# A change to a kernel

A Trainium2 kernel in Tile. Each change is traced through the code before it is run; then its result is given, and at the end why.

## The inputs

From the reference program:

~~~python
D_MODEL = 1024
BATCH = 1
SEQ = 256
DEPTH = 2
DEC_BATCH = 8
DEC_SEQ = 1
PAST_LEN = 2048
PAGE_SIZE = 128
MIX_WIDTH = D_MODEL
N_MIXERS = 4
GW = MIX_WIDTH // N_MIXERS
HEAD_DIM = 64
NH = GW // HEAD_DIM
LORA_W = 32
LORA_A = 32
LORA_G = 64
RWKV_COLS = 3 * GW + LORA_W + LORA_A + LORA_G
RWKV_SPLITS = [GW, 2 * GW, 3 * GW, 3 * GW + LORA_W, 3 * GW + LORA_W + LORA_A]
RWKV_GN_EPS = 64e-5
HGRN_COLS = 4 * GW
SSM_STATE = 128
SSM_GROUPS = 2
HEADS_PER_GROUP = NH // SSM_GROUPS
CONV_WIDTH = 4
SSM_CONV_CH = GW + 2 * SSM_GROUPS * SSM_STATE
SSM_COLS = GW + SSM_CONV_CH + NH
MLSTM_COLS = 3 * GW + 2 * NH + GW
MLSTM_SPLITS = [GW, 2 * GW, 3 * GW, 3 * GW + NH, 3 * GW + 2 * NH]
IN_COLS = RWKV_COLS + HGRN_COLS + SSM_COLS + MLSTM_COLS
GROUP_SPLITS = [RWKV_COLS, RWKV_COLS + HGRN_COLS, RWKV_COLS + HGRN_COLS + SSM_COLS]
CHUNK = 64
N_MEM = 256
XATTN_HEADS = 4
XATTN_HEAD_DIM = D_MODEL // XATTN_HEADS
D_FF = 4 * D_MODEL
NORM_EPS = 1e-6
f32 = jnp.float32
~~~

The reference program's inputs, by name, type and shape:

~~~text
x_prompt: float32 [1, 256, 1024]
x_sample: float32 [8, 1, 1024]
state_rwkv_wkv: float32 [2, 8, 4, 64, 64]
state_rwkv_shift: float32 [2, 8, 896]
state_hgrn: float32 [2, 8, 4, 64, 64]
state_ssm: float32 [2, 8, 4, 64, 128]
state_ssm_conv: float32 [2, 8, 3, 768]
state_mlstm_C: float32 [2, 8, 4, 64, 64]
state_mlstm_n: float32 [2, 8, 4, 64]
state_mlstm_m: float32 [2, 8, 4]
cache_mem_k: float32 [2, 8, 256, 4, 256]
cache_mem_v: float32 [2, 8, 256, 4, 256]
mem_prompt: float32 [1, 256, 1024]
norm_mix_g: float32 [2, 1024]
w_in: float32 [2, 1024, 3980]
w_out: float32 [2, 1024, 1024]
rwkv_mu: float32 [2, 896]
rwkv_w0: float32 [2, 256]
rwkv_w_up: float32 [2, 32, 256]
rwkv_a0: float32 [2, 256]
rwkv_a_up: float32 [2, 32, 256]
rwkv_g_up: float32 [2, 64, 256]
rwkv_k_k: float32 [2, 256]
rwkv_k_a: float32 [2, 256]
rwkv_r_k: float32 [2, 4, 64]
rwkv_ln_g: float32 [2, 256]
rwkv_ln_b: float32 [2, 256]
hgrn_lb_logits: float32 [2, 256]
hgrn_norm_g: float32 [2, 256]
ssm_conv_w: float32 [2, 4, 768]
ssm_conv_b: float32 [2, 768]
ssm_dt_bias: float32 [2, 4]
ssm_A_log: float32 [2, 4]
ssm_D: float32 [2, 4]
ssm_norm_g: float32 [2, 256]
mlstm_i_bias: float32 [2, 4]
mlstm_f_bias: float32 [2, 4]
mlstm_norm_g: float32 [2, 256]
norm_x_g: float32 [2, 1024]
norm_mem_g: float32 [2, 1024]
xattn_wq: float32 [2, 1024, 1024]
xattn_wk: float32 [2, 1024, 1024]
xattn_wv: float32 [2, 1024, 1024]
xattn_wo: float32 [2, 1024, 1024]
norm_ff_g: float32 [2, 1024]
ff_w1: float32 [2, 1024, 4096]
ff_w2: float32 [2, 4096, 1024]
final_norm_g: float32 [1024]
~~~

## The kernel

This version passes the check below. Parts that the changes do not touch are left out, as marked.

~~~python
from contextlib import ExitStack, contextmanager
import numpy as np
import concourse.bass as bass
import concourse.tile as tile
from concourse import mybir
F32 = mybir.dt.float32
F32R = mybir.dt.float32r
U32 = mybir.dt.uint32
AF = mybir.ActivationFunctionType
ALU = mybir.AluOpType
AX = mybir.AxisListType
DEPTH, DM, TP, NB, NT = 2, 1024, 256, 8, 264
KT = DM // 128
EPS = 1e-6
GN_EPS = 64e-5
WARM = 11
WB = (4, 3)
LATER = 600
HEAD = 8
SUMS_LATER = 45
FINISH_LATER = 40
PACE = (0.85, 0.85)
XPACE = 0.6
ORDER = (1, 0, 3, 2)
DECAY = float(np.exp(-0.5))
C_RW, C_HG, C_SS, C_ML = 0, 896, 1920, 2948
def build_consts():
    p = np.arange(128)
    cols, off, n = [], {}, 0
    def add(name, a):
        nonlocal n
        a = np.asarray(a, np.float32).reshape(128, -1)
        off[name] = (n, a.shape[1])
        n += a.shape[1]
        cols.append(a)
    add("ident", np.eye(128))
    add("blk64", (p[:, None] // 64) == (p[None] // 64))
    t64 = np.arange(64)
    s64 = (p % 64)[:, None]
    add("msi", np.concatenate([t64[None] > s64, t64[None] >= s64], 1))
    add("mh", np.stack([(p // 32) % 2 == 0, (p // 32) % 2 == 1], 1))
    t32 = np.arange(32)
    s32 = (p % 32)[:, None]
    add("id32", t32[None] == s32)
    for w in (1, 2, 4, 8, 16):
        add(f"inv{w}", ((t32[None] // w) % 2 == 1) & (s32 // w == t32[None] // w - 1))
    add("h0", t64[None] == s64)
    for w in (1, 4, 16):
        for d in (1, 2, 3):
            t = (np.arange(0, 64, 4 * w)[:, None] + np.arange(d * w, 4 * w)).reshape(-1)
            add(f"h{w}{d}", s64 // w == t[None] // w - d)
    add("mneg", np.where(p[None] >= p[:, None], 0.0, -1e30))
    add("pick", (p % 32)[:, None] == np.arange(4)[None])
    add("eye8", np.broadcast_to(np.eye(8), (128, 8, 8)))
    add("nsc", np.where(p < 32, -2.0, np.where(p < 64, 0.0, -1.0)))
    add("sgn", np.where(p >= 64, -1.0, 1.0))
    return np.ascontiguousarray(np.concatenate(cols, 1)), off
CONSTS, COFF = build_consts()
def body(tc, A, O, depth=DEPTH):
    nc = tc.nc
    V, S, P, PE = nc.vector, nc.scalar, nc.gpsimd, nc.tensor
    root = ExitStack()
    S.preload_act_table_set("natural_log_exp_and_others")
    def pool(name, bufs=1, space=None, stack=root):
        kw = dict(space=space) if space else {}
        return stack.enter_context(tc.tile_pool(name=name, bufs=bufs, **kw))
    cpool = pool("const")
# ... lines 68 to 73 left out
    def act(out, in_, func, **kw):
        return S.activation(out, in_, func, **kw)
    def tt(out, a, b, op):
        return V.tensor_tensor(out, a, b, op=op)
    def mul(out, a, b):
        return tt(out, a, b, ALU.mult)
    def add(out, a, b):
        return tt(out, a, b, ALU.add)
    def sub(out, a, b):
        return tt(out, a, b, ALU.subtract)
    def pmul(out, a, b):
        return P.tensor_tensor(out, a, b, op=ALU.mult)
    def padd(out, a, b):
        return P.tensor_tensor(out, a, b, op=ALU.add)
    def stt(out, a, s, b, op0, op1, **kw):
        return V.scalar_tensor_tensor(out, in0=a, scalar=s, in1=b, op0=op0, op1=op1, **kw)
    def tsc(out, a, s1, s2, op0, op1):
        return V.tensor_scalar(out, a, s1, s2, op0=op0, op1=op1)
    NBUF = {"X": 8, "G": 8, "J": 12, "R": 13, "B": 9, "a1": 6, "b1": 4, "d1": 4, "ah": 4, "bh": 4, "st": 2, "stmp": 2, "m": 3}
    PBUF = {"pd": 2, "pa": 2, "pb": 2, "pc": 2}
    def T(tag, shape, name, dt=F32):
        return wk.tile(list(shape), dt, tag=tag, name=name, bufs=NBUF[tag])
    def psum(tag, shape, name="pm"):
        return psp.tile(list(shape), F32, tag=tag, name=name, bufs=PBUF[tag])
    def tiny(shape, name, bufs=1):
        return wk.tile(shape, F32, tag=name, name=name, bufs=bufs)
    class Stream:
        def __init__(self, big, one, half, ps):
            self.big, self.one, self.half, self.ps = big, one, half, ps
        def s2(self, name, shape=(128, 2, NT)):
            return T(self.big, shape, name)
        def s1(self, shape, name):
            return T(self.one, shape, name)
        def h5(self, shape, name):
            return T(self.half, shape, name)
        def pst(self, shape, name="pm"):
            return psum(self.ps, shape, name)
        def headsum(self, src):
            out = []
            for j in range(2):
                ps = self.pst([128, NT])
                PE.matmul(ps, lhsT=blk64, rhs=src[:, j], start=True, stop=True)
                out.append(ps)
            return out
    SA, SB, SC = Stream("R", "a1", "ah", "pa"), Stream("B", "b1", "bh", "pb"), Stream("X", "d1", None, "pc")
    def st_(name, shape=(128, 16, 64)):
        return T("st", shape, name)
    def stmp(shape=(128, 16, 64), dt=F32):
        return T("stmp", shape, "stmp", dt)
    def f32(ap):
        return ap.bitcast(F32)
    xTt = xpool.tile([128, KT, NT], F32, name="xT")
    pvt = [cpool.tile([128, NPV + 21], F32, name=f"pv{l}") for l in range(depth)]
    nc.sync.dma_start(xTt[:, 0:2], A["x"][:, 0:2])
    nc.sync.dma_start(pvt[0][:, 0:NPV], A["pv"][0])
    raw0 = wpool.tile([128, 8, 128], F32, tag="raw", name="raw", bufs=WB[0])
# ... lines 130 to 134 left out
    cst = cpool.tile([128, CONSTS.shape[1]], F32, name="cst")
    ones = cpool.tile([128, 128], F32, name="ones")
    epst = cpool.tile([128, 2], F32, name="epst")
    P.memset(ones, 1.0)
    for _ in range(WARM):
        ps = psum("pc", [128, 128], "warm")
        PE.matmul(ps, lhsT=ones, rhs=ones, start=True, stop=True)
# ... lines 142 to 144 left out
    def C(name):
        o, n = COFF[name]
        return cst[:, o:o + n]
    ident, blk64 = C("ident"), C("blk64")
    pickt = cpool.tile([36, 4], F32R, name="pickt")
    pick2 = cpool.tile([36, 2, 128], F32R, name="pick2")
    pick = lambda h: pickt[:, h:h + 1].to_broadcast([36, 128])
    HS = [slice(0, 64), slice(64, 128)]
    PVL = [{nm: pvt[l][:, o:o + n] for nm, (o, n) in POFF.items()} for l in range(depth)]
    def derive(l):
        pv, d, o = pvt[l], PVL[l], [NPV]
        def ex(n, pv=pv, o=o):
            o[0] += n
            return pv[:, o[0] - n:o[0]]
# ... lines 159 to 166 left out
        if l == 0:
            V.memset(d["lb"], 0.0)
            V.memset(d["olb"], 1.0)
        else:
            mx, e0, e1 = (tiny([128, 2], nm) for nm in ("lbmx", "lbe0", "lbe1"))
            tt(mx, d["lb0"], d["lb1"], ALU.max)
# ... lines 173 to 183 left out
    def split(src, h, lo):
        S.copy(h, src)
        sub(lo, src, f32(h))
    def split_g(src, g, h, lo):
        act(h, src, AF.Copy, scale=g)
        stt(lo, src, g, f32(h), ALU.mult, ALU.subtract)
    def pairs(tags, name, n, dt=F32, w=NT):
        ts_ = [T(tags[i % len(tags)], [128, 2, w], name, dt) for i in range(n // 2)]
        return [ts_[k // 2][:, k % 2] for k in range(n)]
    class Norm:
        def __init__(self, g, split_out=True):
            self.g, self.split_out = g, split_out
            self.acc = spool.tile([128, NT], F32, tag="nacc", name="nacc", bufs=1)
            if split_out:
                self.h, self.l = pairs("X", "xh", KT, F32R), pairs("X", "xl", KT, F32R)
        def feed(self, k):
            if self.split_out:
                split_g(xT[k], self.g[:, k:k + 1], self.h[k], self.l[k])
            self.square(k)
        def square(self, k):
            if k == 0:
                act(self.acc, xT[k], AF.Square)
            else:
                sq = spool.tile([128, NT], F32, tag="nsq", name="nsq", bufs=1)
                act(sq, xT[k], AF.Square)
                padd(self.acc, self.acc, sq)
        def finish(self, last=None):
            ps = psum("pc", [128, NT], "pc")
            PE.matmul(ps, lhsT=ones, rhs=self.acc, start=True, stop=last is None)
            if last is not None:
                sq = spool.tile([128, NT], F32, tag="nsq", name="nsq", bufs=1)
                act(sq, xT[last], AF.Square)
                PE.matmul(ps, lhsT=ones, rhs=sq, start=False, stop=True)
            r = spool.tile([128, NT], F32, tag="rstd", name="rstd", bufs=2)
            act(r, ps, AF.Ln, scale=1.0 / DM, bias=eps_c)
            act(r, r, AF.Exp, scale=-0.5)
            return r
    def load_w(src, raw=None):
        if raw is None:
            raw = wpool.tile([128, 8, 128], F32, tag="raw", name="raw", bufs=WB[0])
            nc.sync.dma_start(raw, src)
        ws = []
        for i in (0, 4):
            wh = wpool.tile([128, 4, 128], F32R, tag="wh", name="wh", bufs=WB[1])
            wl = wpool.tile([128, 4, 128], F32R, tag="wl", name="wl", bufs=WB[1])
            split(raw[:, i:i + 4], wh, wl)
            ws.append((wh, wl))
        return ws
    def dense(srcs, h, lo, evac, m, ready=(), tag="pd"):
        ps = psum(tag, [128, NT], tag)[:, 0:h[0].shape[-1]]
        n = 8 * len(srcs)
        for i, src in enumerate(srcs):
            ws = ready or load_w(src)
            for k in range(8):
                wh, wl = ws[k // 4][0][:, k % 4], ws[k // 4][1][:, k % 4]
                x, y = h[i * 8 + k], lo[i * 8 + k]
                PE.matmul(ps, lhsT=wh, rhs=x, start=i * 8 + k == 0, stop=False)
                PE.matmul(ps, lhsT=wh, rhs=y, start=False, stop=False)
                PE.matmul(ps, lhsT=wl, rhs=x, start=False, stop=i * 8 + k == n - 1)
        evac(m, ps)
    def dense_half(src, h, lo, evac):
        for q in range(4):
            ws = load_w(src[q])
            for c in range(2):
                ps = psum("pd", [128, NT], "pd")
                for k in range(4):
                    wh, wl = ws[c][0][:, k], ws[c][1][:, k]
                    PE.matmul(ps, lhsT=wh, rhs=h[k], start=k == 0, stop=False)
                    PE.matmul(ps, lhsT=wh, rhs=lo[k], start=False, stop=False)
                    PE.matmul(ps, lhsT=wl, rhs=h[k], start=False, stop=k == 3)
                evac(2 * q + c, ps)
                yield
    @contextmanager
    def later(n):
        tc.cur_priority += n
        yield
        tc.cur_priority -= n
    def bounce(S_, vec, n, name):
        w = vec.shape[1] * 16
        ps = S_.pst([128, 128])
        PE.transpose(ps[0:w, :], vec.rearrange("p v b j -> p (v b j)"), ident)
        sb = spool.tile([128, 128], F32, tag="bsb", name="bsb", bufs=2)
        S.copy(sb[0:w], ps[0:w])
        sc = dram.tile([n, 8, 2, 128], F32, name=name)
        nc.sync.dma_start(sc.rearrange("v b j c -> (v b j) c"), sb[0:w])
        return sc
    def heads_in(dst, sc, v0, nv):
        src = sc[v0:v0 + nv].rearrange("v b j (h c) -> (b j h) v c", h=2)
        for q in range(4):
            nc.sync.dma_start(dst[q * 32:(q + 1) * 32], src)
    def quarter_in(dst, sc, v0, nv):
        src = sc[v0:v0 + nv].rearrange("v b j (h q i) -> q (b j h) v i", h=2, q=4)
        for q in range(4):
            nc.sync.dma_start(dst[q * 32:(q + 1) * 32], src[q])
    def state_dot(ps, St, cols):
        for j in range(2):
            for b in range(NB):
                for hs in HS:
                    PE.matmul(ps[hs, j, b], lhsT=St[hs, j * 8 + b, :], rhs=cols(hs, j, b), start=True, stop=True)
    def spread(pst, rows, n):
        ps = pst([128, 2, n, NB])
        for j in range(2):
            PE.matmul(ps[:, j], lhsT=f32(pick2[0:4, j]), rhs=rows, start=True, stop=True)
        gb = tiny([128, 2, n, NB], f"gb{n}")
        S.copy(gb, ps)
        return [gb[:, :, i] for i in range(n)]
    VS = slice(TP, NT)
    pending = []
    def sigmoid_(t, in_, scale=-1.0):
        act(t, in_, AF.Exp, scale=scale)
        act(t, t, AF.Ln, bias=1.0)
        act(t, t, AF.Exp, scale=-1.0)
    mixes = {}
    def mixed(i, t):
        h, lo = T("G", [128, 2, NT], "mh", F32R), T("G", [128, 2, NT], "ml", F32R)
        split(t, h, lo)
        mixes[i] = (h, lo)
    def turned(pst, src):
        ps = pst([128, 2, 256])
        for c in range(2):
            for j in range(2):
                PE.transpose(ps[:, c, j * 128:j * 128 + 128], src[:, j, c * 128:c * 128 + 128], ident)
        return ps
    def rwkv(l, pv, PR):
        s2, s1, h5, pst, headsum = SA.s2, SA.s1, SA.h5, SA.pst, SA.headsum
        sho = tiny([128, 7, 9], "sho")
        SHT = tiny([128, 7, 8], "SHT")
        nc.sync.dma_start(SHT, A["shift"][l])
        lw = wk.tile([128, 256], F32, tag="lw", name="lw", bufs=1)
        nc.sync.dma_start(lw, A["lora"][l])
        SWT = st_("SWT")
        nc.sync.dma_start(SWT, A["wkvT"][l])
        def mix(i, dst):
            src = PR[i // 2][:, i % 2]
            t1 = s1([128, NT], "t1")
            act(t1, src[:, 1:265], AF.Copy, scale=pv["omu"][:, i:i + 1])
            mu = pv["rwkv_mu"][:, i:i + 1]
            stt(dst[:, 0:TP], src[:, 0:TP], mu, t1[:, 0:TP], ALU.mult, ALU.add)
            stt(dst[:, TP:NT], SHT[:, i], mu, t1[:, TP:NT], ALU.mult, ALU.add)
            P.tensor_copy(sho[:, i], src[:, 256:265])
        lo = s1([128, NT], "lo")
        mix(6, lo)
        LT = s1([128, NT], "LT")
# ... lines 327 to 331 left out
        for m, (i, dst) in enumerate(((2, k[:, 0]), (3, k[:, 1]), (0, r[:, 0]), (1, r[:, 1]), (4, v[:, 0]), (5, v[:, 1]))):
# ... lines 333 to 355 left out
        for j, ps in enumerate(headsum(nrm)):
# ... lines 357 to 374 left out
        FA = tiny([128, 2, 4], "FA")
# ... lines 376 to 392 left out
        PE.matmul(psd, lhsT=blk64, rhs=pq, start=True, stop=True)
        psr = pst([128, 2, 8, 2])
        state_dot(psr, SWT, lambda hs, j, b: RV[hs, j, b])
        sax = tiny([128, 2, 8, 2], "rsax")
        S.copy(sax, psr)
# ... lines 398 to 402 left out
        vec = tiny([128, 5, 8, 2], "vec5")
        for i, t in enumerate((dec, k2[:, :, VS], kka[:, :, VS], v[:, :, VS], sax[:, :, :, 0])):
            S.copy(vec[:, i].rearrange("p b j -> p j b"), t)
        sc = bounce(SA, vec, 5, f"sc_rw{l}")
        SV = tiny([128, 3, 64], "SV")
# ... lines 408 to 410 left out
        def update():
            SW = st_("SW")
            nc.sync.dma_start(SW, A["wkv"][l])
            yield
            bc = lambda i: SV[:, i:i + 1, :].to_broadcast([128, 16, 64])
            bv = lambda i: SVv[:, i, :, None].to_broadcast([128, 16, 64])
            mul(SW, SW, bc(0))
            tmp = stmp()
# ... lines 419 to 428 left out
        for j in range(2):
            stt(rk[:, j], r[:, j], pv["rwkv_r_k"][:, j:j + 1], k2[:, j], ALU.mult, ALU.mult)
        for j, ps in enumerate(headsum(rk)):
            mul(bon[:, j], ps, v[:, j])
        yield
        BT, KTt = kka, k2
        mul(BT[:, :, 0:TP], kka[:, :, 0:TP], Em)
        AR = [s2("AR", [128, 4, 128]) for _ in range(2)]
        ck = lambda t, j: t[:, j, 0:TP].rearrange("p (c t) -> p c t", t=64)
        for j in range(2):
            mul(AR[j][:, :, 0:64], ck(kk, j), ck(cp, j))
# ... lines 440 to 443 left out
        msi = C("msi")[:, None, :].to_broadcast([128, 4, 128])
        for src, dst in ((BT, M1), (KTt, M2)):
            for j in range(2):
                ps = pst([128, 4, 128])
                for cc in range(4):
                    for hs in HS:
                        PE.matmul(ps[hs, cc, :], lhsT=src[hs, j, cc * 64:cc * 64 + 64], rhs=AR[j][hs, cc, :],
                                  start=True, stop=True)
                mul(dst[j], ps, msi)
                yield
        rows = []
        for nm, src in (("Vr", v), ("Br", BT), ("Kr", KTt)):
            t = s2("rw" + nm, [128, 8, 64])
            ps = turned(pst, src).rearrange("p c (j e d) -> p j c e d", j=2, e=2)
            tv = t.rearrange("p (j c a) d -> p j c a d", j=2, c=2)
            for a, as_ in enumerate(HS):
                for e, hs in enumerate(HS):
                    S.copy(tv[hs, :, :, a], ps[as_, :, :, e])
            rows.append(t)
            yield
        Vr, Br, Kr = rows
        mh0, mh1 = C("mh")[:, 0:1], C("mh")[:, 1:2]
        DA = s1([128, 8, 32], "DA")
# ... lines 467 to 469 left out
        def part(w):
            t = s1([128, 8, 32], "As")
            mul(t, DA, C(f"inv{w}")[:, None, :].to_broadcast([128, 8, 32]))
            return t
# ... lines 474 to 476 left out
        for w in (2, 4, 8, 16):
# ... lines 478 to 485 left out
            Y = s1([128, 8, 32], "Y")
# ... lines 487 to 504 left out
        for _, a1 in lows:
# ... lines 506 to 519 left out
        ST = None
        for cc in range(4):
            yield
            psX = pst([128, 2, 64])
            for j in range(2):
                jc = j * 4 + cc
                for hs in HS:
                    PE.matmul(psX[hs, j, :], lhsT=M2[j][hs, cc, 0:64], rhs=Vr[hs, jc, :], start=True, stop=cc == 0)
                    if cc:
                        PE.matmul(psX[hs, j, :], lhsT=AR[j][hs, cc, 0:64], rhs=ST[hs, j, :], start=False, stop=True)
            X = h5([128, 2, 64], "X")
# ... lines 531 to 533 left out
            for j in range(2):
                for hs in HS:
                    PE.matmul(psU[hs, j, :], lhsT=T6[j][hs, cc, :], rhs=X[hs, j, :], start=True, stop=True)
            U = h5([128, 2, 64], "U")
# ... lines 538 to 540 left out
            for j in range(2):
                jc = j * 4 + cc
                for hs in HS:
                    PE.matmul(psS[hs, j, :], lhsT=Kr[hs, jc, :], rhs=Vr[hs, jc, :], start=True, stop=False)
                    PE.matmul(psS[hs, j, :], lhsT=Br[hs, jc, :], rhs=U[hs, j, :], start=False, stop=True)
            psO = pst([128, 2, 64])
            for j in range(2):
                jc = j * 4 + cc
                for hs in HS:
                    PE.matmul(psO[hs, j, :], lhsT=Vr[hs, jc, :], rhs=M2[j][hs, cc, 64:128], start=True, stop=False)
                    if cc:
# ... lines 552 to 555 left out
            if cc:
                add(Sn, ST, psS)
                mul(Sn, Sn, fac)
            else:
                mul(Sn, psS, fac)
            ST = Sn
# ... lines 562 to 565 left out
        dv = s2("dv")
        for j, ps in enumerate(headsum(Ot)):
            stt(dv[:, j], ps, -1.0 / 64, Ot[:, j], ALU.mult, ALU.add)
        yield
        sq = s2("sq2")
        act(sq, dv, AF.Square)
        rs = s2("rs")
        for j, ps in enumerate(headsum(sq)):
            act(rs[:, j], ps, AF.Ln, scale=1.0 / 64, bias=gneps_c)
        act(rs, rs, AF.Exp, scale=-0.5)
# ... lines 576 to 581 left out
    def hgrn(l, pv, PH):
        s2, s1, h5, pst, headsum = SB.s2, SB.s1, SB.h5, SB.pst, SB.headsum
        q, f, iv, g = PH
        V.tensor_scalar_max(f, f, -80.0)
        SHT = st_("SHT_")
        nc.sync.dma_start(SHT, A["hgrnT"][l])
        kx, fx = s2("hk"), s2("hf")
        act(kx, f, AF.Exp, scale=-1.0)
        act(fx, kx, AF.Ln, bias=1.0)
        act(fx, fx, AF.Exp, scale=-1.0)
        for j in range(2):
            stt(kx[:, j], kx[:, j], pv["olb"][:, j:j + 1], fx[:, j], ALU.mult, ALU.mult)
            act(fx[:, j], fx[:, j], AF.Identity, scale=pv["olb"][:, j:j + 1], bias=pv["lb"][:, j:j + 1])
        yield
        for t in (q, g):
# ... lines 597 to 600 left out
        fq, kq = tiny([128, 2, 8], "hfq"), tiny([128, 2, 8], "hkq")
        mul(fq, fx[:, :, VS], q[:, :, VS])
        mul(kq, kx[:, :, VS], q[:, :, VS])
        psd = pst([128, 2, 8])
        PE.matmul(psd, lhsT=blk64, rhs=kq, start=True, stop=True)
        psr = pst([128, 2, 8, 1])
        state_dot(psr, SHT, lambda hs, j, b: fq[hs, j, b:b + 1])
        so = tiny([128, 2, 8], "hso")
        mul(so, iv[:, :, VS], psd)
        add(so, so, psr[:, :, :, 0])
        vec = tiny([128, 3, 8, 2], "vec3")
        for i, t in enumerate((fx, kx, iv)):
            S.copy(vec[:, i].rearrange("p b j -> p j b"), t[:, :, VS])
        sc = bounce(SB, vec, 3, f"sc_hg{l}")
        SV = tiny([128, 1, 64], "hSV")
        heads_in(SV, sc, 2, 1)
        SQ = tiny([128, 2, 16], "hSQ")
        quarter_in(SQ, sc, 0, 2)
        def update():
            SH = st_("SH")
            nc.sync.dma_start(SH, A["hgrn"][l])
            yield
            bk = lambda i: SQ[:, i, :, None].to_broadcast([128, 16, 64])
            mul(SH, SH, bk(0))
            tmp = stmp()
            mul(tmp, SV.to_broadcast([128, 16, 64]), bk(1))
            add(SH, SH, tmp)
            nc.sync.dma_start(O["o_shgrn"][l], SH)
        pending.append(update())
        def rows(src, t):
            S.copy(t, turned(pst, src))
            return t
        yield
        Vr = rows(iv, s2("hVr", [128, 2, 256]))
        yield
        Ac = s2("hAc", [128, 2, 4, 64])
        K = kx[:, :, 0:TP]
        tiles = [[t.rearrange("p j t -> p (j t)"), T("B", [128, 2 * NT], "hQL")] for t in (f, q)]
        def quads(kt, cols, n):
            ps = [pst([128, 4, n]) for _ in HS]
            for i in range(4):
                for a, as_ in enumerate(HS):
                    t0 = i % 2 * 128 + a * 64
                    for e, hs in enumerate(HS):
                        PE.matmul(ps[e][as_, i, :], lhsT=kt[hs, i // 2, t0:t0 + 64], rhs=cols(hs, i // 2, t0),
                                  start=True, stop=True)
            return ps
        ps = quads(kx, lambda hs, j, t0: q[hs, j, t0:t0 + 64], 64)
        for e in range(2):
            mul(Ac[:, e], ps[e], C("h0")[:, None, :].to_broadcast([128, 4, 64]))
        by4 = lambda t, w: t.rearrange("p (g b w) -> p g b w", b=4, w=w)
        sevens = lambda t, w: t[:, 0:448].rearrange("p (g s w) -> p g s w", s=7, w=w)
        for j in range(2):
            mul(sevens(tiles[0][j], 1)[:, :, 0:4], by4(q[:, j, 0:TP], 1), by4(fx[:, j, 0:TP], 1))
        tw = fx[:, :, 0:TP]
        prod = T("B", [128, 2 * NT], "hpr")
        for lev, w in enumerate((1, 4, 16)):
            yield
            ng = 64 // w
            QL = [sevens(t, w) for t in tiles[lev % 2]]
            F = [tw[:, j].rearrange("p (g b) -> p g b", b=4) for j in range(2)]
            wide = lambda t: t[:, :, :, None].to_broadcast([128, t.shape[1], t.shape[2], w])
            for j in range(2):
                mul(QL[j][:, :, 4:6], QL[j][:, :, 2:4], wide(F[j][:, :, 1:3]))
                mul(QL[j][:, :, 6:7], QL[j][:, :, 5:6], wide(F[j][:, :, 1:2]))
            ps = quads(K, lambda hs, j, t0: QL[j][hs, t0 // (4 * w):(t0 + 64) // (4 * w), 1:7].rearrange("p g s w -> p g (s w)"), 96)
            for e in range(2):
                src = ps[e].rearrange("p c (g t) -> p c g t", g=16 // w)
                dst = Ac[:, e].rearrange("p c (g t) -> p c g t", g=16 // w)
                for d, c0 in ((1, 0), (2, 3 * w), (3, 5 * w)):
                    n = (4 - d) * w
                    m = C(f"h{w}{d}").rearrange("p (g t) -> p g t", t=n)[:, None].to_broadcast([128, 4, 16 // w, n])
                    V.copy_predicated(dst[:, :, :, d * w:4 * w], m.bitcast(U32), src[:, :, :, c0:c0 + n])
            tn = tiny([128, 2, ng], f"htw{w}")
            fv = tw.rearrange("p j (g b) -> p j g b", b=4)
            pair = prod[:, 0:4 * ng].rearrange("p (j g b) -> p j g b", j=2, b=2)
            p3, s3 = (prod[:, o:o + 2 * ng].rearrange("p (j g) -> p j g", j=2) for o in (256, 384))
            mul(pair, fv[:, :, :, 0::2], fv[:, :, :, 1::2])
            mul(p3, pair[:, :, :, 0], fv[:, :, :, 2])
            mul(s3, pair[:, :, :, 1], fv[:, :, :, 1])
            mul(tn, pair[:, :, :, 0], pair[:, :, :, 1])
            kv = K.rearrange("p j (g b w) -> p j g b w", b=4, w=w)
            for b, s_ in enumerate((s3, pair[:, :, :, 1], fv[:, :, :, 3])):
                mul(kv[:, :, :, b], kv[:, :, :, b], wide(s_))
            for j in range(2):
                if w == 16:
                    Q = q[:, :, 0:TP]
                    dst, up = by4(Q[:, j], w), lambda t: t
                else:
                    dst = sevens(tiles[(lev + 1) % 2][j], 4 * w)[:, :, 0:4].rearrange("p g b (c w) -> p g c b w", w=w)
                    up = lambda t: t.rearrange("p (g b) w -> p g b w", b=4)
                for b, s_ in enumerate((None, fv[:, j, :, 0], pair[:, j, :, 0], p3[:, j])):
                    if b:
                        mul(dst[:, :, b], up(QL[j][:, :, b]), up(s_[:, :, None].to_broadcast([128, ng, w])))
                    else:
                        S.copy(dst[:, :, 0], up(QL[j][:, :, 0]))
            tw = tn
        def cross():
            ps = pst([128, 4, 64])
            for i in range(4):
                t0 = i % 2 * 128
                for hs in HS:
                    PE.matmul(ps[hs, i, :], lhsT=K[hs, i // 2, t0:t0 + 64], rhs=Q[hs, i // 2, t0 + 64:t0 + 128],
                              start=True, stop=True)
            return ps
        yield
        psD = cross()
        n = TP // 128
        qv = Q.rearrange("p j (n two w) -> p j n two w", two=2, w=64)
        kv = K.rearrange("p j (n two w) -> p j n two w", two=2, w=64)
        tv = tw.rearrange("p j (n two) -> p j n two", two=2)
        tn = tiny([128, 2, n], "htw64")
        mul(kv[:, :, :, 0], kv[:, :, :, 0], tv[:, :, :, 1:2].to_broadcast([128, 2, n, 64]))
        mul(qv[:, :, :, 1], qv[:, :, :, 1], tv[:, :, :, 0:1].to_broadcast([128, 2, n, 64]))
        mul(tn, tv[:, :, :, 0], tv[:, :, :, 1])
        tw = tn
        yield
        Kr = rows(K, f.rearrange("p j t -> p (j t)")[:, 0:2 * TP].rearrange("p (c d) -> p c d", c=2))
        At = [s2("hAt", [128, 4, 128]) for _ in HS]
        for e, hs in enumerate(HS):
            V.memset(At[e][64:128, :, 0:64], 0.0)
            S.copy(At[e][0:64, :, 64:128], psD[hs])
            for as_ in HS:
                S.copy(At[e][as_, :, as_], Ac[as_, e])
        yield
        psG = pst([128, 4, 64])
        for i in range(4):
            for h, hs in enumerate(HS):
                d = slice(i // 2 * 128 + h * 64, i // 2 * 128 + h * 64 + 64)
                PE.matmul(psG[hs, i, :], lhsT=Kr[:, i % 2, d], rhs=Vr[:, i % 2, d], start=True, stop=True)
        Ot = s2("hOt")
        Ss = [h5([128, 2, 64], f"hS{c}") for c in range(2)]
        V.tensor_copy(Ss[0], psG.rearrange("p (j c) v -> p j c v", c=2)[:, :, 0])
        for j in range(2):
            stt(Ss[1][:, j], Ss[0][:, j], tw[:, j, 1:2], psG[:, j * 2 + 1], ALU.mult, ALU.add)
        nc.sync.dma_start(O["o_hgrn"][l], Ss[1])
        yield
        psO = pst([128, 4, 128])
        for i in range(4):
            j, c = i // 2, i % 2
            for h, hs in enumerate(HS):
                PE.matmul(psO[hs, i, :], lhsT=Vr[:, c, j * 128 + h * 64:j * 128 + h * 64 + 64], rhs=At[h][:, i, :],
                          start=True, stop=c == 0)
            for hs in HS if c else ():
                PE.matmul(psO[hs, i, :], lhsT=Ss[0][hs, j, :], rhs=Q[hs, j, 128:256], start=False, stop=True)
        S.copy(Ot[:, :, 0:TP], psO.rearrange("p (j c) t -> p j (c t)", c=2))
# ... lines 747 to 750 left out
        rs = s2("hrs")
        for j, ps in enumerate(headsum(sq)):
            act(rs[:, j], ps, AF.Ln, scale=1.0 / 64, bias=eps_c)
        act(rs, rs, AF.Exp, scale=-0.5)
# ... lines 755 to 759 left out
    def small_rows(l, pv, psr, rstd):
        s1 = SB.s1
        y = wk.tile([128, NT], F32, tag="sy", name="sy", bufs=1)
# ... lines 763 to 769 left out
        sp = wk.tile([128, NT], F32, tag="ssp", name="ssp", bufs=1)
# ... lines 771 to 777 left out
        return sp, y
    def chunk_cols(S_, rows, tag):
        out = S_.s1([128, 2, 128], tag)
        ps = S_.pst([128, 2, 128])
        for i in range(2):
            PE.transpose(ps[:, i, :], rows[:, i * 128:(i + 1) * 128], ident)
        V.tensor_copy(out, ps)
        return out
    def mamba(l, pv, CAT, smp, Z, sp):
        s2, s1, h5, pst, headsum = SC.s2, SC.s1, SC.h5, SC.pst, SC.headsum
        XSs = []
        HT = [st_("HT", (128, 8, 128)) for _ in range(2)]
# ... lines 790 to 796 left out
        V.tensor_reduce(c1, cs, axis=AX.X, op=ALU.add)
        for g in range(3):
            X = s2("XS")
# ... lines 800 to 822 left out
        rs3 = dram.tile([8, 4], F32, name=f"sc_md{l}")
# ... lines 824 to 831 left out
        PE.matmul(psd, lhsT=ones, rhs=bc, start=True, stop=True)
# ... lines 833 to 855 left out
        vec = tiny([128, 2, 8, 2], "vec2")
        for i, t in enumerate((xdt, Bs[:, :, VS])):
            S.copy(vec[:, i].rearrange("p b j -> p j b"), t)
        sc = bounce(SC, vec, 2, f"sc_ma{l}")
        sx = tiny([128, 1, 16], "msx")
        quarter_in(sx, sc, 0, 1)
        BC = tiny([128, 128], "mBC")
# ... lines 863 to 865 left out
        def update():
            SS = [st_("SS", (128, 8, 128)) for _ in range(2)]
            for i in range(2):
                nc.sync.dma_start(SS[i], A["ssm"][l][:, i * 8:i * 8 + 8])
            for i in range(2):
                yield
                tmp = stmp((128, 8, 128))
                mul(tmp, BC[:, None, :].to_broadcast([128, 8, 128]),
                    sx[:, 0, i * 8:i * 8 + 8, None].to_broadcast([128, 8, 128]))
                stt(SS[i], SS[i], s8, tmp, ALU.mult, ALU.add)
                nc.sync.dma_start(O["o_sssm"][l][:, i * 8:i * 8 + 8], SS[i])
        pending.append(update())
        yield
        RT = s1([128, TP], "RT")
        V.memset(RT, 0.0)
        one = ones[0:4]
# ... lines 882 to 885 left out
        RP = T("d1", [36, TP], "RP", F32R)
# ... lines 887 to 894 left out
        yield
        cols = chunk_cols(SC, RT, "mcols")
        ncum = tiny([128, 2, 4], "mncum")
        V.tensor_scalar_mul(ncum, cols[:, :, 0:4], -1.0)
        wend = tiny([128, 2, 4], "mwend")
        act(wend, cols[:, :, 96:100], AF.Exp)
        dtc = cols[:, :, 32:36]
        rowsx = s2("mrx", [128, 2, 4, 64])
        xw = s2("mxw", [128, 2, 4, 64])
# ... lines 904 to 923 left out
        for j in range(2):
# ... lines 925 to 927 left out
            G = s2("mG", [128, 384])
# ... lines 929 to 932 left out
        Y = s2("mY")
        for j in range(2):
# ... lines 935 to 939 left out
            for i in range(2):
# ... lines 941 to 943 left out
                stt(Lm[:, 256:384], psb[:, i, 128:256], ncum[:, 1, h:h + 1], mneg, ALU.add, ALU.min)
                act(Lm[:, 128:256], psb[:, i, 128:256], AF.Exp, bias=cols[:, 0, 64 + h:65 + h])
                dg = Lm.rearrange("p (c t) -> p c t", c=3)[:, 0::2]
                act(dg, dg, AF.Exp)
                mul(Lm, Lm, Gs[j])
                Lms.append(Lm)
                yield
            for i, hs in enumerate(HS):
                PE.matmul(psY[hs, j, :], lhsT=rowsx[:, 0, 2 * j + i], rhs=Lms[i][:, 0:256], start=True, stop=False)
            for i, hs in enumerate(HS):
                PE.matmul(psY[hs, j, 128:256], lhsT=rowsx[:, 1, 2 * j + i], rhs=Lms[i][:, 256:384],
                          start=False, stop=True)
# ... lines 956 to 973 left out
    def mlstm(l, pv, PQ, sp, y):
        s2, s1, h5, pst, headsum = SB.s2, SB.s1, SB.h5, SB.pst, SB.headsum
        SCT = st_("SCT")
# ... lines 977 to 989 left out
        rs3 = dram.tile([8, 4], F32, name=f"sc_ml{l}")
# ... lines 991 to 1005 left out
        PE.matmul(psd, lhsT=blk64, rhs=pq, start=True, stop=True)
# ... lines 1007 to 1029 left out
        def update():
            NS = tiny([128, 64], "lNS")
            nc.sync.dma_start(NS, A["mn"][l])
            SCs = st_("SC")
            nc.sync.dma_start(SCs, A["mC"][l])
            yield
            stt(NS, NS, m8, kg[:, 0], ALU.mult, ALU.add)
            nc.sync.dma_start(O["o_sn"][l], NS[0:32])
            tmp = stmp()
            mul(tmp, kg.to_broadcast([128, 16, 64]), sv[:, 0, :, None].to_broadcast([128, 16, 64]))
            stt(SCs, SCs, m8, tmp, ALU.mult, ALU.add)
            nc.sync.dma_start(O["o_sC"][l], SCs)
        pending.append(update())
        yield
        RL = s1([128, TP], "RL")
        RM = s2("RM", [36, 2, TP])
        V.memset(RM, 0.0)
        V.memset(RL, 0.0)
        one = ones[0:4]
# ... lines 1049 to 1065 left out
        RP = T("B", [36, 2, TP], "RPm", F32R)
# ... lines 1067 to 1069 left out
        cols = chunk_cols(SB, RL, "lcols")
# ... lines 1071 to 1076 left out
        Kr = s2("lKr", [128, 2, 256])
# ... lines 1078 to 1106 left out
        Y = s2("lY")
# ... lines 1108 to 1152 left out
        for j, ps in enumerate(headsum(sq)):
# ... lines 1154 to 1162 left out
    def memkv_units(l, pv, tag):
        st = {"h": pairs([tag], "mgh", KT, F32R, TP), "l": pairs([tag], "mgl", KT, F32R, TP)}
        kv = dram.tile([128, 4, 4, 256], F32, name=f"kvd{l}")
        memsc[l] = kv
        def prep():
            acc = spool.tile([128, NT], F32, tag="macc", name="macc", bufs=1)[:, 0:TP]
            st["acc"] = acc
            for i in range(4):
                mt = T("m", [128, 2, TP], "mt")
                nc.sync.dma_start(mt, A["mem"][:, 2 * i:2 * i + 2])
                for c in range(2):
# ... lines 1174 to 1178 left out
                    else:
                        sq = spool.tile([128, NT], F32, tag="msq", name="msq", bufs=1)
                        act(sq[:, 0:TP], m, AF.Square)
                        add(acc, acc, sq[:, 0:TP])
        def scale():
            st["rb"] = spool.tile([128, TP], F32, tag="mrb", name=f"mrb{l}")
            ps = psum("pd", [128, NT], "pd")[:, 0:TP]
            PE.matmul(ps, lhsT=ones, rhs=st["acc"], start=True, stop=True)
            act(st["rb"], ps, AF.Ln, scale=1.0 / DM, bias=eps_c)
            act(st["rb"], st["rb"], AF.Exp, scale=-0.5)
            st["rc"] = tiny([128, 2], "mrc")
            ps = psum("pd", [128, 2], "pd")
            for m in range(2):
                PE.matmul(ps[:, m:m + 1], lhsT=st["acc"][:, m * 128:m * 128 + 128], rhs=ones[:, 0:1], start=True, stop=True)
            act(st["rc"], ps, AF.Ln, scale=1.0 / DM, bias=eps_c)
            act(st["rc"], st["rc"], AF.Exp, scale=-0.5)
        def kunit(g):
            t = T("m", [128, 2, TP], "mk")
            for c in range(2):
                dense([A["wk"][l, 2 * g + c]], st["h"], st["l"], lambda m, ps: mul(t[:, m], ps, st["rb"]), c)
                if c == 0:
                    yield
            nc.sync.dma_start(kv[:, g, 0:2], t)
            nc.sync.dma_start(O["o_mk"][l, g], t)
# ... lines 1203 to 1221 left out
        def go():
            scale()
            for unit in (kunit, vunit):
                for g in range(4):
                    yield from unit(g)
                    yield
        return prep, go
    def xattn(l, qT, OH, OL):
        s2, s1 = SB.s2, SB.s1
        KVm = []
        def load_kv(h):
            KVm.append(st_("KVm", (128, 4, 256)))
            nc.sync.dma_start(KVm[h], memsc[l][:, h])
# ... lines 1235 to 1237 left out
        rows = {}
        def cached(src, b, p):
            out = []
            for hh in range(2):
                i = rows.get("n", 0)
                rows["n"] = i + 1
                t = T("J" if i % 24 < 12 else "R", [128, 2, 256], "KV")
                nc.sync.dma_start(t, src[l, b, 2 * p + hh])
                out.append(t)
            return out
        def two(ps, lhs, src, b0, p):
            kv = [cached(src, b0 + a, p) for a in range(2)]
            for i in range(2):
                for hh in range(2):
                    for a in range(2):
                        b, g = b0 + a, (hh * 2 + a) * 32
                        PE.matmul(ps[g:g + 8, :], lhsT=lhs[:, hh, i, b * 8:b * 8 + 8], rhs=kv[a][hh][:, i],
                                  start=b < 2 and i == 0, stop=b >= NB - 2 and i == 1)
# ... lines 1256 to 1300 left out
        def prompt(h):
            KH, VH = ([t[:, 0], t[:, 1]] for t in (stmp((128, 2, 2, 256), F32R) for _ in range(2)))
            QH = [T("B", [128, 2, TP], "qs", F32R) for _ in range(2)]
            PH = [T("X", [128, 2, TP], "PT", F32R) for _ in range(2)]
# ... lines 1305 to 1343 left out
        def prompts(p):
            yield from prompt(2 * p)
            yield from prompt(2 * p + 1)
        return sample, prompts
    def weave(gens, fill, pace):
        live, due = list(gens), 0.0
        while live:
            for g in list(live):
                if next(g, 0) == 0:
                    live.remove(g)
            due += pace
            while due >= 1.0:
                next(fill, 0)
                due -= 1.0
        for _ in fill:
            pass
    def layer(l):
# ... lines 1361 to 1385 left out
        PR = [T("J", [128, 2, 265], f"PR{i}") for i in range(4)]
# ... lines 1387 to 1389 left out
        def ev(m, ps):
            if m < 7:
                mul(PR[m // 2][:, m % 2, 1:265], ps, rstd)
            else:
                small.append(small_rows(l, pv, ps, rstd))
# ... lines 1395 to 1411 left out
        def proj(m0, name, order=(0, 1, 2, 3)):
            out = [T("J", [128, 2, NT], f"{name}{i}") for i in range(4)]
            def go():
                for i in order:
                    for c in range(2):
                        dense([A["w_in"][l, m0 + 2 * i + c]], xh, xl, lambda m, ps: mul(out[i][:, m], ps, rstd), c)
                        yield
            return out, go()
# ... lines 1420 to 1426 left out
                def ev_c(m, ps, t=t):
                    mul(t[:, m, 3:259], ps[:, 0:TP], rstd[:, 0:TP])
                    mul(smp[0][:, 2 * g + m, :, 3], ps[:, TP:NT], rstd[:, TP:NT])
# ... lines 1430 to 1441 left out
        def fill():
            yield from d_hg
            yield from d_ml
            yield from d_ma
            yield from mem
        fill = fill()
        def chain_b():
            yield from hgrn(l, pv, PH)
            for _ in d_ml:
                pass
            yield from mlstm(l, pv, PQ, sp, y)
        def chain_c():
            while len(Z) == 0:
                yield
            for _ in d_ma:
                pass
            yield from mamba(l, pv, CAT, smp[0], Z[0], sp)
# ... lines 1459 to 1471 left out
        for _ in fill:
            pass
        def residual(norm):
            def ev(m, ps):
                add(xT[m], xT[m], ps)
                norm.feed(m)
            return ev
# ... lines 1479 to 1488 left out
        def wq():
            for m in range(8):
                dense([A["wq"][l, m]], norm.h, norm.l, lambda m, ps: mul(qT[m // 2][:, m % 2], ps, rstd), m)
                yield
        wq = wq()
        for _ in range(4):
            next(wq)
        OH, OL = ([T("G", [128, 2, NT], nm, F32R) for _ in range(4)] for nm in ("oh", "ol"))
# ... lines 1497 to 1501 left out
        for _ in wo(1, residual(norm)):
# ... lines 1503 to 1507 left out
        def ev_f(m, ps):
            t = SA.s1([128, NT], "fft")
            stt(t, ps, 0.0, rstd, ALU.max, ALU.mult)
            s = SB.s1([128, NT], "ffs")
            act(s, t, AF.Square)
            split(s, hh[m], hl[m])
# ... lines 1514 to 1521 left out
        def updates():
            for u in pending:
                yield from u
            pending.clear()
# ... lines 1526 to 1530 left out
        for _ in upd:
# ... lines 1532 to 1551 left out
VECS = [("rwkv_mu", 7), ("rwkv_w0", 2), ("rwkv_a0", 2), ("rwkv_k_k", 2), ("rwkv_k_a", 2), ("rwkv_r_k", 2),
# ... lines 1553 to 1555 left out
POFF, NPV = {}, 0
# ... lines 1557 to 1559 left out
_OUTS = [("o_y", (128, 8, NT)), ("o_wkv", (DEPTH, 128, 2, 64)), ("o_shift", (DEPTH, 128, 7, 9)),
# ... lines 1561 to 1565 left out
def pack(x):
    x = {k: np.asarray(v) for k, v in x.items()}
    A = {"consts": CONSTS}
    t = np.concatenate([x["x_prompt"][0], x["x_sample"][:, 0]], 0)
    A["x"] = t.T.reshape(KT, 128, NT).transpose(1, 0, 2)
    A["mem"] = x["mem_prompt"][0].T.reshape(KT, 128, TP).transpose(1, 0, 2)
    def tiles(w):
        d, k, n = w.shape
        w = w.reshape(d, k // 1024, 8, 128, n // 128, 128).transpose(0, 4, 1, 3, 2, 5)
        return w if k > 1024 else w[:, :, 0]
# ... lines 1576 to 1585 left out
    A["wv"] = w.reshape(DEPTH, 4, 2, 128, 8, 128)
    def halves(w):
        w = w.reshape(DEPTH, 2, 4, 128, 4, 2, 128).transpose(0, 1, 4, 3, 5, 2, 6)
        return w.reshape(DEPTH, 2, 4, 128, 8, 128)
# ... lines 1590 to 1615 left out
    def quarters(s):
        return s.reshape(DEPTH, NB, 4, 4, 16, -1).transpose(0, 3, 1, 2, 4, 5).reshape(DEPTH, 128, 16, -1)
# ... lines 1618 to 1631 left out
    pair = lambda a: a.reshape(DEPTH, 2, 64, 2, -1).transpose(0, 3, 1, 2, 4).reshape(DEPTH, 1, 4, 64, -1)
# ... lines 1633 to 1644 left out
    return tuple(np.ascontiguousarray(a) for a in r)
def kernel(**inputs):
# ... lines 1647 to 1650 left out
    for name, a in pack(inputs).items():
        arrays["in_" + name] = a
        A[name] = nc.dram_tensor("in_" + name, a.shape, mybir.dt.from_np(a.dtype), kind="ExternalInput").ap()
    for name, shape in _OUTS:
        O[name] = nc.dram_tensor("out_" + name, shape, F32, kind="ExternalOutput").ap()
# ... lines 1656 to 1660 left out
~~~

## The check

Each version is built for the chip and then run in the instruction-level simulator with its race detector on. The run must end, and the outputs must be finite and agree with the reference within bounds. A version can fail by a data race, a semaphore race, a deadlock, NaN or inf, wrong values, a read of memory that it has not written, or a refusal by the build. The simulator fills memory that was never written with NaN and refuses most reads of bytes that still belong to an earlier tile. Tile gives a tile its slot at its first write; tiles of one tag take their slots in the order in which the code first writes them, while other ready work may be reordered; a deadlock over slots is found when the kernel is built.

## Change 1, to the kernel above

~~~diff
--- before.py
+++ after.py
@@ -45,10 +45,9 @@
     for w in (1, 2, 4, 8, 16):
         add(f"inv{w}", ((t32[None] // w) % 2 == 1) & (s32 // w == t32[None] // w - 1))
     add("h0", t64[None] == s64)
-    for w in (1, 4, 16):
-        for d in (1, 2, 3):
-            t = (np.arange(0, 64, 4 * w)[:, None] + np.arange(d * w, 4 * w)).reshape(-1)
-            add(f"h{w}{d}", s64 // w == t[None] // w - d)
+    for w in (1, 2, 4, 8, 16, 32):
+        t = t64[t64 // w % 2 == 1][None]
+        add(f"h{w}", s64 // w == t // w - 1)
     add("mneg", np.where(p[None] >= p[:, None], 0.0, -1e30))
     add("pick", (p % 32)[:, None] == np.arange(4)[None])
     add("eye8", np.broadcast_to(np.eye(8), (128, 8, 8)))
@@ -635,65 +634,37 @@
         yield
         Ac = s2("hAc", [128, 2, 4, 64])
         K = kx[:, :, 0:TP]
-        tiles = [[t.rearrange("p j t -> p (j t)"), T("B", [128, 2 * NT], "hQL")] for t in (f, q)]
-        def quads(kt, cols, n):
+        Q = f[:, :, 0:TP]
+        def quads(cols, n):
             ps = [pst([128, 4, n]) for _ in HS]
             for i in range(4):
                 for a, as_ in enumerate(HS):
                     t0 = i % 2 * 128 + a * 64
                     for e, hs in enumerate(HS):
-                        PE.matmul(ps[e][as_, i, :], lhsT=kt[hs, i // 2, t0:t0 + 64], rhs=cols(hs, i // 2, t0),
+                        PE.matmul(ps[e][as_, i, :], lhsT=K[hs, i // 2, t0:t0 + 64], rhs=cols(hs, i // 2, t0),
                                   start=True, stop=True)
             return ps
-        ps = quads(kx, lambda hs, j, t0: q[hs, j, t0:t0 + 64], 64)
+        ps = quads(lambda hs, j, t0: q[hs, j, t0:t0 + 64], 64)
+        mul(Q, q[:, :, 0:TP], fx[:, :, 0:TP])
         for e in range(2):
             mul(Ac[:, e], ps[e], C("h0")[:, None, :].to_broadcast([128, 4, 64]))
-        by4 = lambda t, w: t.rearrange("p (g b w) -> p g b w", b=4, w=w)
-        sevens = lambda t, w: t[:, 0:448].rearrange("p (g s w) -> p g s w", s=7, w=w)
-        for j in range(2):
-            mul(sevens(tiles[0][j], 1)[:, :, 0:4], by4(q[:, j, 0:TP], 1), by4(fx[:, j, 0:TP], 1))
-        tw = fx[:, :, 0:TP]
-        prod = T("B", [128, 2 * NT], "hpr")
-        for lev, w in enumerate((1, 4, 16)):
-            yield
-            ng = 64 // w
-            QL = [sevens(t, w) for t in tiles[lev % 2]]
-            F = [tw[:, j].rearrange("p (g b) -> p g b", b=4) for j in range(2)]
-            wide = lambda t: t[:, :, :, None].to_broadcast([128, t.shape[1], t.shape[2], w])
-            for j in range(2):
-                mul(QL[j][:, :, 4:6], QL[j][:, :, 2:4], wide(F[j][:, :, 1:3]))
-                mul(QL[j][:, :, 6:7], QL[j][:, :, 5:6], wide(F[j][:, :, 1:2]))
-            ps = quads(K, lambda hs, j, t0: QL[j][hs, t0 // (4 * w):(t0 + 64) // (4 * w), 1:7].rearrange("p g s w -> p g (s w)"), 96)
+        tw, prod, o = fx[:, :, 0:TP], T("B", [128, 2 * NT], "hpr"), 0
+        for w in (1, 2, 4, 8, 16, 32):
+            yield
+            ng = TP // (2 * w)
+            halves = lambda t: t.rearrange("p j (g two w) -> p j g two w", two=2, w=w)
+            ps = quads(lambda hs, j, t0: Q[hs, j, t0:t0 + 64].rearrange("p (g two w) -> p g two w", two=2, w=w)[:, :, 1], 32)
+            tv = tw.rearrange("p j (g two) -> p j g two", two=2)
+            tn = prod[:, o:o + 2 * ng].rearrange("p (j g) -> p j g", j=2)
+            o += 2 * ng
+            mul(tn, tv[:, :, :, 0], tv[:, :, :, 1])
+            for t, c in ((K, 0), (Q, 1)):
+                mul(halves(t)[:, :, :, c], halves(t)[:, :, :, c],
+                    tv[:, :, :, 1 - c, None].to_broadcast([128, 2, ng, w]))
+            by = lambda t: t.rearrange("p c (g w) -> p c g w", w=w)
             for e in range(2):
-                src = ps[e].rearrange("p c (g t) -> p c g t", g=16 // w)
-                dst = Ac[:, e].rearrange("p c (g t) -> p c g t", g=16 // w)
-                for d, c0 in ((1, 0), (2, 3 * w), (3, 5 * w)):
-                    n = (4 - d) * w
-                    m = C(f"h{w}{d}").rearrange("p (g t) -> p g t", t=n)[:, None].to_broadcast([128, 4, 16 // w, n])
-                    V.copy_predicated(dst[:, :, :, d * w:4 * w], m.bitcast(U32), src[:, :, :, c0:c0 + n])
-            tn = tiny([128, 2, ng], f"htw{w}")
-            fv = tw.rearrange("p j (g b) -> p j g b", b=4)
-            pair = prod[:, 0:4 * ng].rearrange("p (j g b) -> p j g b", j=2, b=2)
-            p3, s3 = (prod[:, o:o + 2 * ng].rearrange("p (j g) -> p j g", j=2) for o in (256, 384))
-            mul(pair, fv[:, :, :, 0::2], fv[:, :, :, 1::2])
-            mul(p3, pair[:, :, :, 0], fv[:, :, :, 2])
-            mul(s3, pair[:, :, :, 1], fv[:, :, :, 1])
-            mul(tn, pair[:, :, :, 0], pair[:, :, :, 1])
-            kv = K.rearrange("p j (g b w) -> p j g b w", b=4, w=w)
-            for b, s_ in enumerate((s3, pair[:, :, :, 1], fv[:, :, :, 3])):
-                mul(kv[:, :, :, b], kv[:, :, :, b], wide(s_))
-            for j in range(2):
-                if w == 16:
-                    Q = q[:, :, 0:TP]
-                    dst, up = by4(Q[:, j], w), lambda t: t
-                else:
-                    dst = sevens(tiles[(lev + 1) % 2][j], 4 * w)[:, :, 0:4].rearrange("p g b (c w) -> p g c b w", w=w)
-                    up = lambda t: t.rearrange("p (g b) w -> p g b w", b=4)
-                for b, s_ in enumerate((None, fv[:, j, :, 0], pair[:, j, :, 0], p3[:, j])):
-                    if b:
-                        mul(dst[:, :, b], up(QL[j][:, :, b]), up(s_[:, :, None].to_broadcast([128, ng, w])))
-                    else:
-                        S.copy(dst[:, :, 0], up(QL[j][:, :, 0]))
+                V.copy_predicated(Ac[:, e].rearrange("p c (g two w) -> p c g two w", two=2, w=w)[:, :, :, 1],
+                                  by(C(f"h{w}")[:, None]).to_broadcast([128, 4, 32 // w, w]).bitcast(U32), by(ps[e]))
             tw = tn
         def cross():
             ps = pst([128, 4, 64])
@@ -715,7 +686,7 @@
         mul(tn, tv[:, :, :, 0], tv[:, :, :, 1])
         tw = tn
         yield
-        Kr = rows(K, f.rearrange("p j t -> p (j t)")[:, 0:2 * TP].rearrange("p (c d) -> p c d", c=2))
+        Kr = rows(K, q.rearrange("p j t -> p (j t)")[:, 0:2 * TP].rearrange("p (c d) -> p c d", c=2))
         At = [s2("hAt", [128, 4, 128]) for _ in HS]
         for e, hs in enumerate(HS):
             V.memset(At[e][64:128, :, 0:64], 0.0)
~~~

### Trace

1. The hunks in order.
- Hunk 1, `build_consts`: nine masks `h{w}{d}` become six masks `h1`..`h32`, each `[128, 32]`; `cst` shrinks and later offsets move through `COFF`.
- Hunk 2, `hgrn`: `tiles` (two tag "B" tiles) and `tiny` `htw1/4/16` go; `Q = f[:, :, 0:TP]`; `quads` fixes `lhsT=K`; six radix-2 levels use PSUM tag "pb" tiles `[128, 4, 32]`, `prod` at a running offset `o`, in-place `mul` on `K` and `Q`, and `copy_predicated` into `Ac`.
- Hunk 3: `Kr` lands in the bytes of `q` instead of `f`.

2. Masks. For w=1, `t` is the odd columns 1..63, 32 of them, true where s = t-1. For w=4, `t` = 4..7, 12..15, ...; t=13 gives 13//4-1 = 2, so s in 8..11. For w=32, `t` = 32..63 and s in 0..31. The names `h1`, `h2`, `h4`, `h8`, `h16`, `h32` do not collide with `h0` or `mh`. The deleted names were read only by the deleted `C(f"h{w}{d}")`. The six levels plus `h0` cover each pair s<=t of a 64-chunk once, at the level of the highest differing bit. The rest of `Ac` is the zero from `mul(Ac[:, e], ps[e], h0)`.

3. The invariant. Entering level w, `Q[t]` must be q[t] times the product of fx from its w-block start to t, `K[s]` must be kx[s] times the product from s+1 to its w-block end, and `tw` the w-block products. Start: `mul(Q, q[:, :, 0:TP], fx[:, :, 0:TP])`, `K` = kx, `tw` = fx. At w=1, s=4, t=5 the score is kx[4]·q[5]·f5, the right decay. The update `(K, 0)` multiplies the even half by `tv[..., 1]`: K[4] takes f5. `(Q, 1)` multiplies the odd half by `tv[..., 0]`: Q[5] takes f4. At w=2, s=4, t=7: K[4] carries f5, Q[7] carries f6·f7, together f5·f6·f7. At w=32, s=0, t=63: f1..f31 times f32..f63. After it `K`, `Q`, `tw` are at block 64 with `tw` of shape `[128, 2, 4]`, which is what `cross` and `tv = tw.rearrange("p j (n two) -> p j n two", two=2)` with n=2 take.

4. Is `f` free to become `Q`? Its last reader as a gate is `act(kx, f, AF.Exp, scale=-1.0)`, earlier in program order, and Tile orders the VectorE write after that ScalarE read through the tile's access history. Lines 597 to 600, the loop over `(q, g)`, are left out. `Q` is read only in columns 0:256, all written by the one `mul`. Its last read is `rhs=Q[hs, j, 128:256]` in `psO`, and hunk 3 took `Kr` off `f`, so nothing overwrites it before then.

5. Is `q` free to become `Kr`? `q` is `[128, 2, 264]`, 528 columns flat; `[:, 0:2 * TP]` takes 512. Its printed readers are `fq`, `kq` (columns `VS`), the `h0` `quads` and `mul(Q, ...)`, all written before `rows(K, ...)`. The flat range 0:512 covers j=0 columns 256:264, but `fq` and `kq` have consumed those. No printed line reads `q` afterwards except as `Kr[:, i % 2, d]`; lines 747 to 750 and 755 to 759 are left out.

6. `prod` offsets. ng = 128, 64, 32, 16, 8, 4, so 2·ng = 256, 128, 64, 32, 16, 8 and `o` runs 0, 256, 384, 448, 480, 496, ending at 504, inside 528. Level 2 reads 0:256 and writes 256:384; level 32 reads 480:496 and writes 496:504. Source and destination never overlap. `tv` is taken from `tw` before `tw = tn`, so the updates use the current level's products, and each `tn` is fully written before the next level reads it.

7. In-place updates against the matmuls. In each level `quads` is written before the two `mul` calls on `halves(t)`. The matmuls must see the old `K` and `Q`; these are write-after-read edges from TensorE to VectorE on the tiles `kx` and `f`, which Tile tracks. The next level's matmuls wait on the `mul` writes. Output and first input of each `mul` are the same elements, all operands start at partition 0, and shapes are `[128, 2, ng, w]` on the three sides, three free dims.

8. Slots on tag "B", 9 buffers. Before: `kx`, `fx`, `Vr`, `Ac`, two `hQL`, `prod`, two `At` make 9. After: 7 up to `At`. `prod` now lives longer, until `tv` is read after `cross`; `tn = tiny([128, 2, n], "htw64")` then replaces it. With `Ot` the count is 8, and by then `fx` and `prod` have had their last printed readers. First writes run `kx`, `fx`, `Vr`, `Ac`, `prod`, `At`, in code order. The count up to `At` falls.

9. PSUM tag "pb", 2 buffers. The `h0` pair holds both slots until the two `mul(Ac[:, e], ...)`. `mul(Q, ...)` sits before them on VectorE and needs no PSUM. In a level, VectorE runs `tn`, the `K` update, the `Q` update, then the two `copy_predicated` that free the slots. The updates wait on this level's matmuls, which need slots freed by the previous level's copies, earlier in the VectorE stream. No cycle forms. Each tile is 4×32×4 = 512 bytes in one bank.

10. Matmul hazards. `ps[e]` gets only writes whose operands start at `hs` = `HS[e]`, so each row tile has its own bank; the Trainium skill, "PSUM — Partial Sum Buffer", states that different row tiles must not write one bank at once while column tiles may. Every matmul has `start=True, stop=True`; it clears bits, not data, and nothing accumulates. Coverage: i = 0..3 times a = 0, 1 writes all 128 partitions × 4 × 32, so the copies read no unwritten PSUM. For i=3, a=1: t0 = 192, j=1, columns 192:256.

11. Operand shapes. The `rhs` is `[64, 32//w, w]`, 32 columns, into `ps[e][as_, i, :]` of 32. At w=1 it is step 2 with a unit last dim; at w=32 it is `[64, 1, 32]`. Offsets count fp32 elements, so alignment holds. For `copy_predicated`, the destination is `[128, 4, 32//w, w]` (64 = g·2·w), the source `by(ps[e])` is `[128, 4, 32//w, w]`, and the mask is `[128, 1, 32//w, w]` broadcast along c. Column order matches: index g·w+x stands for t = 2gw+w+x in the mask, the `rhs` and the destination. One input is in PSUM, all start at partition 0. The new form is `[:, None]` before `rearrange` and a `bitcast(U32)` between equal 4-byte types; whether the builder treats unit dims at w=1 specially, the Trainium skill does not say.

12. Finite values. fx lies in 0..1, so products only shrink; unselected score entries are finite and masked out. Partition p = a·64+s matches `s64 = p % 64`.

13. Weighing. The arithmetic reproduces the block-64 state, offsets stay in bounds, slots and space fall, and no cycle appears. The riskiest new access is the overwrite of `q` by `Kr` while `Q` is still needed; `Q = f[:, :, 0:TP]` closes it, since `Q` no longer lives in `q`. The residual risk is a builder refusal of the unit-dim patterns at w=1 or w=32, with no printed line pointing to one. The forecast is a pass.

Verdict before the run: it passes the check (chance of passing: 85 in 100).

### Result

The version passed the check. It also gave the right result on a Trainium2 chip.

## Why change 1 passed

A near version failed with a data race:

~~~text
PsumBankConflict: PSUM bank conflict (core 0): PE WRITE(pm_1289) and the earlier PE WRITE(pm_1289) both use PSUM bank 6, partitions 0-31, and nothing orders them: the earlier instruction is PE instruction #575 and engine PE is only synchronized with PE instructions through #518. PSUM collision: two Tensor Engine matmuls from different row tiles (stationary operands at SBUF partitions 0 and 64, tiling mode 64x64) write the same PSUM bank quadrant (partitions 0-63 and 0-63) without ordering. The PE array runs different row tiles of one tiling mode concurrently; on trn2 this is NRT error 1004 (PSUM_COLLISION) at 4 or more fp32 columns per matmul and silently wrong sums at 1-2 columns.
[cut]
~~~

From that version to this one:

~~~diff
--- before.py
+++ after.py
@@ -633,19 +633,20 @@
         Vr = rows(iv, s2("hVr", [128, 2, 256]))
         yield
-        Ac = s2("hAc", [128, 8, 64])
+        Ac = s2("hAc", [128, 2, 4, 64])
         K = kx[:, :, 0:TP]
         Q = f[:, :, 0:TP]
         def quads(cols, n):
-            ps = pst([128, 8, n])
+            ps = [pst([128, 4, n]) for _ in HS]
             for i in range(4):
                 for a, as_ in enumerate(HS):
                     t0 = i % 2 * 128 + a * 64
                     for e, hs in enumerate(HS):
-                        PE.matmul(ps[as_, e * 4 + i, :], lhsT=K[hs, i // 2, t0:t0 + 64], rhs=cols(hs, i // 2, t0),
+                        PE.matmul(ps[e][as_, i, :], lhsT=K[hs, i // 2, t0:t0 + 64], rhs=cols(hs, i // 2, t0),
                                   start=True, stop=True)
             return ps
         ps = quads(lambda hs, j, t0: q[hs, j, t0:t0 + 64], 64)
         mul(Q, q[:, :, 0:TP], fx[:, :, 0:TP])
-        mul(Ac, ps, C("h0")[:, None, :].to_broadcast([128, 8, 64]))
+        for e in range(2):
+            mul(Ac[:, e], ps[e], C("h0")[:, None, :].to_broadcast([128, 4, 64]))
         tw, prod, o = fx[:, :, 0:TP], T("B", [128, 2 * NT], "hpr"), 0
         for w in (1, 2, 4, 8, 16, 32):
@@ -662,6 +663,7 @@
                     tv[:, :, :, 1 - c, None].to_broadcast([128, 2, ng, w]))
             by = lambda t: t.rearrange("p c (g w) -> p c g w", w=w)
-            V.copy_predicated(Ac.rearrange("p c (g two w) -> p c g two w", two=2, w=w)[:, :, :, 1],
-                              by(C(f"h{w}")[:, None]).to_broadcast([128, 8, 32 // w, w]).bitcast(U32), by(ps))
+            for e in range(2):
+                V.copy_predicated(Ac[:, e].rearrange("p c (g two w) -> p c g two w", two=2, w=w)[:, :, :, 1],
+                                  by(C(f"h{w}")[:, None]).to_broadcast([128, 4, 32 // w, w]).bitcast(U32), by(ps[e]))
             tw = tn
         def cross():
@@ -691,5 +693,5 @@
             S.copy(At[e][0:64, :, 64:128], psD[hs])
             for as_ in HS:
-                S.copy(At[e][as_, :, as_], Ac[as_, e * 4:e * 4 + 4])
+                S.copy(At[e][as_, :, as_], Ac[as_, e])
         yield
         psG = pst([128, 4, 64])
~~~

It holds because the score matmuls in `quads` keep the two heads in separate PSUM banks. The inner loop `for e, hs in enumerate(HS)` alternates `lhsT=K[hs, ...]` between SBUF partitions 0 and 64, two row tiles, while the output partitions `as_` stay fixed. The Trainium skill, "PSUM — Partial Sum Buffer", states that different row tiles must not write one bank at once, while column tiles may; the message reports it for one bank quadrant, and `cross` writes one bank from both row tiles on different partitions. `ps = [pst([128, 4, n]) for _ in HS]` with `ps[e][as_, i, :]` gives each row tile its own tile, hence its own bank. These lines already protected the kernel above; change 1 kept them.

The near version used one tile, `pst([128, 8, n])`: 2048 bytes at n=64, 1024 at n=32, one bank either way. `ps[as_, e * 4 + i, :]` put e=0 and e=1 on the same partitions of that bank, only in different columns. The message matches: both writes to `pm_1289`, bank 6, stationary partitions 0 and 64, output partitions 0-63 twice; likely the first pair of the `h0` call. The near version on a chip: not run.

The other risk, overwriting `Q`, is closed by `Q = f[:, :, 0:TP]` with `Kr` moved into `q`.

The trace in hindsight. The forecast was right. Step 10 closed the hazard that failed the near version: each row tile writes its own `ps[e]`. Steps 3 to 5 settled arithmetic and buffer swap; step 13 ranked the swap riskiest.

Two false phrases. Step 9: "Each tile is 4×32×4 = 512 bytes" holds for the six levels; the `h0` pair is 4×64×4 = 1024 bytes, still one bank. Step 11 counts `bitcast(U32)` as part of the new form, but the deleted lines already had `m.bitcast(U32)`; they also already had unit dims in `copy_predicated`, at w=16 and at w=1 with d=3.

Steps 4 and 5 rested on left-out lines touching `q`; step 8 counted tag "B" from printed lines only. The pass settles both, and step 11's doubt: the build accepts the unit-dim patterns at w=1 and w=32. The chip run, not the simulator, confirms the result on hardware.

To carry over. When a change rewrites matmuls of one tiling mode whose stationary operands start at different SBUF partitions (0 and 64) and write the same output partitions, check that each row tile has its own PSUM tile or that something orders the writes; disjoint columns of one bank do not separate them.
